# A change to a kernel

A Trainium2 kernel in raw Bass. Each change is traced through the code before it is run; then its result is given, and at the end why.

## The inputs

From the reference program:

~~~python
D_MODEL = 1024
BATCH = 1
SEQ = 512
DEPTH = 2
DEC_BATCH = 8
DEC_SEQ = 16
PAST_LEN = 1024
CHUNK = 64
N_EVEN = (DEPTH + 1) // 2
N_ODD = DEPTH // 2
H_A = 4
DK_A = 64
DV_A = 128
R_A = 16
GATE_NORM_A = 16.0
A_QK = H_A * DK_A
A_V = H_A * DV_A
H_B = 8
D_B = 64
B_W = H_B * D_B
BAND_CHUNKS = 8
WIN_B = BAND_CHUNKS * CHUNK
MAX_REL = 128
H_C = 16
D_C = 64
C_W = H_C * D_C
Q_BLOCK = 128
FOX_BIAS_INIT = 2.0
D_FF = 2816
EPS = 1e-6
E_IN = 2 * A_QK + 2 * A_V + R_A + 3 * B_W
O_IN = 3 * C_W + H_C
kernel_name = "hybrid_streaming_gla_band_fox_macaron"
_drawn_inputs = setup_inputs
def setup_inputs(seed: int = 0) -> dict:
    key = jax.random.key(seed)
    ks = iter(jax.random.split(key, 32))
    def nrm(shape, scale):
        return jax.random.normal(next(ks), shape, jnp.float32) * scale
    lb = min(WIN_B, PAST_LEN)
    return {
        "x_prompt": nrm((BATCH, SEQ, D_MODEL), 1.0),
        "x_sample": nrm((DEC_BATCH, DEC_SEQ, D_MODEL), 1.0),
        "state_gla": nrm((N_EVEN, DEC_BATCH, H_A, DK_A, DV_A), 0.5),
        "cache_band_k": nrm((N_EVEN, DEC_BATCH, lb, H_B, D_B), 1.0),
        "cache_band_v": nrm((N_EVEN, DEC_BATCH, lb, H_B, D_B), 1.0),
        "cache_fox_k": nrm((N_ODD, DEC_BATCH, PAST_LEN, H_C, D_C), 1.0),
        "cache_fox_v": nrm((N_ODD, DEC_BATCH, PAST_LEN, H_C, D_C), 1.0),
        "cache_fox_logf": jax.nn.log_sigmoid(FOX_BIAS_INIT + nrm((N_ODD, DEC_BATCH, PAST_LEN, H_C), 1.0)),
        "norm_g": 1.0 + nrm((DEPTH, 3, D_MODEL), 0.05),
        "ffn_w_gu": nrm((DEPTH, 2, D_MODEL, 2 * D_FF), D_MODEL ** -0.5),
        "ffn_w_down": nrm((DEPTH, 2, D_FF, D_MODEL), D_FF ** -0.5),
        "even_w_in": nrm((N_EVEN, D_MODEL, E_IN), D_MODEL ** -0.5),
        "gla_w_alpha_up": nrm((N_EVEN, R_A, A_QK), R_A ** -0.5),
        "gla_b_alpha": nrm((N_EVEN, A_QK), 0.1),
        "gla_norm_g": 1.0 + nrm((N_EVEN, DV_A), 0.05),
        "band_rel_bias": nrm((N_EVEN, H_B, 2 * MAX_REL + 1), 0.5),
        "even_w_out": nrm((N_EVEN, A_V + B_W, D_MODEL), (A_V + B_W) ** -0.5),
        "odd_w_in": nrm((N_ODD, D_MODEL, O_IN), D_MODEL ** -0.5),
        "fox_b_f": FOX_BIAS_INIT + nrm((N_ODD, H_C), 0.1),
        "odd_w_out": nrm((N_ODD, C_W, D_MODEL), C_W ** -0.5),
        "final_norm_g": 1.0 + nrm((D_MODEL,), 0.05),
    }
def setup_inputs(seed=0):
    import zlib
    import numpy as np
    out = dict(_drawn_inputs(seed))
    spreads = {}
    factors = {}
    for name, (base, spread) in spreads.items():
        noise = np.random.default_rng([zlib.crc32(name.encode()), seed]).standard_normal(out[name].shape)
        drawn = base * np.exp(spread * noise) if base else spread * noise
        out[name] = __import__('jax').numpy.asarray(drawn.astype(out[name].dtype))
    for name, factor in factors.items():
        out[name] = (out[name] * factor).astype(out[name].dtype)
    return out
~~~

## The kernel

This version passes the check below. Parts that the changes do not touch are left out, as marked.

~~~python
import numpy as np
import concourse.bass as bass
from concourse import mybir
from contextlib import ExitStack
F32 = mybir.dt.float32
F32R = mybir.dt.float32r
BF16 = mybir.dt.bfloat16
I32 = mybir.dt.int32
ALU = mybir.AluOpType
ACT = mybir.ActivationFunctionType
P = 128
D_MODEL, SEQ, DEC_BATCH, DEC_SEQ, PAST = 1024, 512, 8, 16, 1024
T = SEQ + DEC_BATCH * DEC_SEQ
TT = T // P
KT = D_MODEL // P
HALF = T // 2
D_FF = 2816
# ... lines 18 to 21 left out
R_A = 16
# ... lines 23 to 25 left out
SLAB = 16 * P
NEG = -1e30
LOWEST = -3e38
RSQRT_SEED = 1597463007.0
FF_TILES = D_FF // P
GROUPS = ((0, 6), (6, 14), (14, 22))
# ... lines 32 to 38 stand in the diff
OUT_SLABS = 4
MIX_SLABS = 1 + IN_SLABS + TOK_SLABS + OUT_SLABS
IN_UNITS = 1 + 2 * IN_SLABS + 4 * TOK_SLABS
# ... lines 42 to 44 left out
def plan():
    out, slab, unit, norm, side = [], 0, 0, 0, 0
    for kind, index in (("ffn", 0), ("even", 0), ("ffn", 1), ("ffn", 2), ("odd", 0), ("ffn", 3)):
        out.append(dict(kind=kind, index=index, slab=slab, unit=unit, norm=norm, side=side,
                        next_side=side if kind == "ffn" else 1 - side))
# ... lines 50 to 54 left out
def trunk_program(nc, ins, outs):
    PLAN, _, UNITS, NORMS = plan()
# ... lines 57 to 59 left out
    at_w = at_x + KT * T * 4
# ... lines 61 to 64 left out
    at_g = at_a + 40 * T * 4
    at_acc = at_g + 4 * T * 4
    at_c = at_acc + T * 4
    def place(name, shape, dt, at):
        return nc.alloc_sbuf_tensor_at(name, shape, dt, offset=at)
    x_res = place("x_res", [P, KT, T], F32, at_x)
    xn = [(place(f"xn_hi{e}", [P, KT, T], F32R, at_in[e]), place(f"xn_lo{e}", [P, KT, T], F32R, at_in[e] + KT * T * 4))
          for e in range(2)]
    at_xs, at_ffh = (at_a, at_a + 16 * T * 4), (at_a + 24 * T * 4, at_a)
    hid = [(place(f"h_hi{e}", [P, 8, T], F32R, at_ffh[e]), place(f"h_lo{e}", [P, 8, T], F32R, at_ffh[e] + 8 * T * 4))
# ... lines 75 to 88 stand in the diff
        size = int(np.prod(shape[1:])) * (2 if dt == BF16 else 4)
        t = place(name, shape, dt, c_at[0])
        c_at[0] += (size + 31) // 32 * 32
# ... lines 92 to 113 left out
    at_dead = (c_at[0] + 63) // 64 * 64
# ... lines 115 to 121 left out
    chunk_last = const("chunk_last", [P, 2, 16])
    at_e = (c_at[0] + 63) // 64 * 64
    end = nc.sbuf_usable_end
# ... lines 125 to 143 stand in the diff
    va = place("va", [P, TT, 512], F32, at_h + 8 * tile_b)
    qb = place("qb", [P, 4, T], F32, at_h + 12 * tile_b)
    kb = place("kb", [P, 4, T], F32, at_h + 16 * tile_b)
    vb = place("vb", [P, TT, 512], F32, at_h + 20 * tile_b)
# ... lines 148 to 192 left out
    ps = ctx.enter_context(nc.psum_tensor("ps", [P, 8, 512], F32))
# ... lines 194 to 197 left out
    def halves(ap):
        return ap.rearrange("p (a c) -> p a c", a=2)
# ... lines 200 to 203 left out
    def row_of(t, j, lo=0, hi=None):
# ... lines 205 to 208 left out
    def sem(name):
        if name not in made:
            made[name] = ctx.enter_context(nc.semaphore(name))
        return made[name]
    x_loaded = [sem(f"x_loaded{i}") for i in range(KT // 2)]
    gains_loaded, consts_loaded = sem("gains_loaded"), sem("consts_loaded")
    raw_loaded = [sem("raw_loaded0"), sem("raw_loaded1")]
    hi_done, lo_done = sem("hi_done"), sem("lo_done")
    unit_ready, unit_free = sem("unit_ready"), sem("unit_free")
    silu_done, h_hi_done, h_lo_done = sem("silu_done"), sem("h_hi_done"), sem("h_lo_done")
    sq_done, acc_done = sem("sq_done"), sem("acc_done")
    rs_step, diag_done = sem("rs_step"), sem("diag_done")
    stats_ready, y_done, xn_hi_done, xn_lo_done = sem("stats_ready"), sem("y_done"), sem("xn_hi_done"), sem("xn_lo_done")
    prod_done, logit_done = sem("prod_done"), sem("logit_done")
# ... lines 223 to 230 stand in the diff
    def slab_src(ph, kind, s):
        k = ph["index"]
        mix = 0 if ph["kind"] == "even" else 1
        src = {"up_a": ins["w_up"][k], "down_a": ins["w_down_a"][k], "up_b": ins["w_up"][k],
               "down_b": ins["w_down_b"][k], "in": ins["w_in"][mix], "out": ins["w_out"][mix]}[kind]
        return src[bass.ds(s, 1)].rearrange("o p c -> p (o c)"), src.shape[2]
    RAW_COUNT, HI_COUNT, UP_BEFORE = [], [], []
    for ph in PLAN:
        for n in range(FFN_SLABS if ph["kind"] == "ffn" else MIX_SLABS):
            at_ = n
            up = False
            mixed = False
            if ph["kind"] == "ffn":
                for g_, (lo, hi) in enumerate(GROUPS):
                    if at_ < hi - lo + KT:
                        up, mixed = at_ < hi - lo, at_ >= hi - lo and g_ == 1
# ... lines 247 to 253 stand in the diff
    def load_slabs(sp, ph, kind, first, count, n0):
        for s in range(count):
            src, width = slab_src(ph, kind, first + s)
            n = n0 + s
            sp.wait_ge(lo_done, n - 1)
            sp.dma_start(w_raw[:, n % 2, 0:width], src).then_inc(raw_loaded[n % 2], 16)
    def load_ffn(sp, ph):
        f, n = ph["index"], ph["slab"]
        for g_, (lo, hi) in enumerate(GROUPS):
            for t in range(lo, hi):
# ... lines 264 to 270 stand in the diff
                raw, loaded = w_raw[:, n % 2, :], raw_loaded[n % 2]
                if g_ == 0:
                    sp.dma_start(raw[:, 0:6 * P], ins["w_down_a"][f, d, :, 0:6 * P]).then_inc(loaded, 16)
                elif g_ == 1:
                    sp.dma_start(raw[:, 0:6 * P], ins["w_down_a"][f, d, :, 6 * P:]).then_inc(loaded, 16)
                    sp.dma_start(raw[:, 6 * P:8 * P], ins["w_down_b"][f, d, :, 0:2 * P]).then_inc(loaded, 16)
                else:
                    sp.dma_start(raw[:, 0:8 * P], ins["w_down_b"][f, d, :, 2 * P:]).then_inc(loaded, 16)
                n += 1
    def small_load(sp, ph):
        n = ph["slab"]
        sp.wait_ge(lo_done, n - 1)
        dst = w_raw[:, n % 2, 0:KT * P].rearrange("p (k c) -> p k c", c=P)[:, :, 0:R_A]
        sp.dma_start(dst, ins["w_small"][0 if ph["kind"] == "even" else 1]).then_inc(raw_loaded[n % 2], 16)
    def hi_next(i, step, u, n0, units_before, cols=SLAB):
# ... lines 286 to 290 left out
    def lo_next(pool, n, slot, cols=SLAB, up_before=None):
# ... lines 292 to 295 left out
    def mm_tile(unit, slot, tile0, kts, a_hi, a_lo, before_k=None):
# ... lines 297 to 318 left out
        for _ in range(3):
# ... lines 320 to 348 left out
        bank = 2 * ((q0 + 1) % 4)
# ... lines 350 to 355 left out
        bank = 2 * ((q0 + 1) % 4)
# ... lines 357 to 361 left out
        bank = 2 * ((q0 + 1) % 4)
# ... lines 363 to 383 left out
        hi, lo = xn[side]
# ... lines 385 to 401 left out
    def sq_act(act, m, u, sq_base):
# ... lines 403 to 408 left out
        nc.scalar.activation(gate[:, u % 2, :], row_of(x_res, m), ACT.Square).then_inc(sq_done, 1)
    def clear_sum(dve):
        nc.vector.memset(sq_sum[:, :], 0.0).then_inc(acc_done, 1)
    def up_at(ph, t):
        g_ = [lo <= t < hi for lo, hi in GROUPS].index(True)
        return ph["index"] * FF_TILES + t, ph["slab"] + t + KT * g_, g_
# ... lines 415 to 432 stand in the diff
        blocks, first = xs[ph["side"]]
        if name == "P5":
            return first
        j = ("P1", "P2", "P3", "P7", "P6", "P4").index(name)
        return blocks[0][:, j, :, :], blocks[1][:, j, :, :]
    def xs_act(act, ph, m, pos, between=None):
        r, b = ph["norm"], ph["side"]
        (hi, lo), (t_hi, t_lo) = xs[b]
        g_col = gains[:, r * KT + m:r * KT + m + 1]
        h0, s0 = hi_before(ph, pos), sum_before(ph, pos)
# ... lines 443 to 452 left out
        r, hi = ph["norm"], xs[ph["side"]][0][0]
# ... lines 454 to 460 left out
        hi = xs[ph["side"]][0][0]
# ... lines 462 to 469 left out
    def xs_dve(dve, ph, m, pos, between=None, scaled=None):
        scaled = prod[:, 0, :] if scaled is None else scaled
        r = ph["norm"]
        (hi, lo), (t_hi, t_lo) = xs[ph["side"]]
        g_col = gains[:, r * KT + m:r * KT + m + 1]
        h0, s0, l0 = hi_before(ph, pos), sum_before(ph, pos), lo_before(ph, pos)
        if m < 4:
            if m >= 2 or ph["index"]:
                dve.wait_ge(xs_lo_done, l0 - 2 if m else l0)
            nc.vector.tensor_tensor(out=x_diff(m), in0=x_res[:, m, HALF:T], in1=x_res[:, m, 0:HALF],
                                    op=ALU.subtract).then_inc(xs_sum, 1)
            dve.wait_ge(xs_hi_done, h0 + 1)
            nc.vector.scalar_tensor_tensor(out=lo[:, 0, m, :], in0=x_res[:, m, 0:HALF], scalar=g_col,
                                           in1=hi[:, 0, m, :].bitcast(F32), op0=ALU.mult,
                                           op1=ALU.subtract).then_inc(xs_lo_done, 1)
            dve.wait_ge(xs_hi_done, h0 + 2)
            nc.vector.scalar_tensor_tensor(out=t_lo[:, m, :], in0=x_diff(m), scalar=g_col,
                                           in1=t_hi[:, m, :].bitcast(F32), op0=ALU.mult,
                                           op1=ALU.subtract).then_inc(xs_lo_done, 1)
# ... lines 489 to 494 stand in the diff
                                       scalar=minus_gains[:, r * KT + a:r * KT + a + 1], in1=scaled[:, HALF:T],
                                       op0=ALU.mult, op1=ALU.add).then_inc(xs_sum, 1)
        dve.wait_ge(xs_sum, s0 + 1)
        nc.vector.scalar_tensor_tensor(out=x_sums[:, 1, :], in0=x_res[:, a, 0:HALF],
                                       scalar=gains[:, r * KT + a:r * KT + a + 1], in1=x_sums[:, 0, :],
                                       op0=ALU.mult, op1=ALU.add).then_inc(xs_sum, 1)
# ... lines 501 to 509 stand in the diff
        nc.vector.tensor_tensor(out=lo[:, 3:6, a, :], in0=x_sums[:, :, :], in1=hi[:, 3:6, a, :].bitcast(F32),
                                op=ALU.subtract).then_inc(xs_lo_done, 1)
# ... lines 512 to 551 stand in the diff
        if not given:
            act.wait_ge(raw_loaded[n % 2], RAW_COUNT[n])
# ... lines 554 to 615 stand in the diff
            pe.wait_ge(evicted, 7 * u + READ_AT[name])
    def ffn_stats(pe, ph):
        r = ph["norm"]
# ... lines 619 to 639 left out
    def ffn_norm_dve(dve, ph):
        r = ph["norm"]
        dve.wait_ge(stats_ready, r + 1)
        rs_chain(dve, ps[:, STATS_BANK, 0:TT], 0, TT, RS_NORM0[r])
# ... lines 644 to 649 left out
    def ffn_inv_act(act, ph):
        act.wait_ge(stats_spread, ph["index"] + 1)
        nc.scalar.activation(inv_rms[:, :], flat(STATS_BANK, 2, T), ACT.Copy).then_inc(inv_ready, 1)
    stats_spread = sem("stats_spread")
    def ffn_pe(pe, ph):
        h_hi, h_lo = hid[ph["side"]]
        def product(t, name):
            u, n, g_ = up_at(ph, t)
            first = t == 0
# ... lines 659 to 678 stand in the diff
                if first:
                    xs_wait(pe, ph, name, k)
                cols = slice(k * P, (k + 1) * P)
                for i, (w_part, x_part) in enumerate(((wb_hi, x_hi), (wb_hi, x_lo), (wb_lo, x_hi))):
                    last = nc.tensor.matmul(ps[:, bank, 0:HALF], w_part[:, slot, cols], x_part[:, k, :],
                                            start=k == 0 and i == 0, stop=k == 3 and i == 2)
            last.then_inc(product_done, 1)
        for g_, (lo, hi) in enumerate(GROUPS):
# ... lines 687 to 693 stand in the diff
            n0, q0 = down_at(ph, g_)
            u_last = up_at(ph, hi - 1)[0]
            hb = ph["index"] * FF_TILES + lo
# ... lines 697 to 705 stand in the diff
                        (lambda k: pe.wait_ge(h_lo_done, hb + k + 1)) if d == 0 else None).then_inc(unit_ready, 1)
    def ffn_act(act, ph):
        h_hi, h_lo = hid[ph["side"]]
        f0 = ph["index"] * FF_TILES
        nxt = PLAN[PLAN.index(ph) + 1] if ph is not PLAN[-1] else None
        def gate_silu(t):
            u = f0 + t
            act.wait_ge(gate_ready, u + 1)
            nc.scalar.activation(gate[:, t % 2, :], gate[:, t % 2, :], ACT.Silu).then_inc(silu_done, 1)
        def hidden_hi(t, lo):
            act.wait_ge(prod_done, f0 + t + 1)
            nc.scalar.activation(h_hi[:, t - lo, :], prod[:, t % 2, :], ACT.Copy).then_inc(h_hi_done, 1)
        for g_, (lo, hi) in enumerate(GROUPS):
            n0, q0 = down_at(ph, g_)
            cols = (hi - lo) * P
            for t in range(lo, hi):
# ... lines 722 to 755 stand in the diff
            follow = (nxt, 0) if last else (ph, hi)
            blocks = not last or (nxt is not None and nxt["kind"] == "ffn")
# ... lines 758 to 772 left out
    def block_free(ph, g_):
        if ph["unit"] + KT * g_ == 0:
            return None, 0
        return unit_ready, ph["unit"] + KT * g_
    def ffn_pool(pool, ph):
        nxt = PLAN[PLAN.index(ph) + 1] if ph is not PLAN[-1] else None
        for g_, (lo, hi) in enumerate(GROUPS):
# ... lines 780 to 788 stand in the diff
                plain_lo_step(pool, ph, hi, "A11")
            elif nxt is not None and nxt["kind"] == "ffn":
                plain_lo_step(pool, nxt, 0, "A11")
            elif nxt is not None:
# ... lines 793 to 801 left out
        nc.vector.memset(own_head[64:P, 1:2], 1.0).then_inc(masks_cast, 1)
    def ffn_dve(dve, ph):
# ... lines 804 to 822 stand in the diff
                                    in1=h_hi[:, t - lo, :].bitcast(F32), op=ALU.subtract).then_inc(h_lo_done, 1)
        def hidden(t):
            dve.wait_ge(evicted, 7 * (f0 + t) + 7)
            dve.wait_ge(silu_done, f0 + t + 1)
            nc.vector.tensor_tensor(out=prod[:, t % 2, :], in0=prod[:, t % 2, :], in1=gate[:, t % 2, :],
                                    op=ALU.mult).then_inc(prod_done, 1)
        for g_, (lo, hi) in enumerate(GROUPS):
            n0, q0 = down_at(ph, g_)
            if ph["index"] == 0 and g_ == 1:
                dve.wait_ge(masks_cast, 3)
            for t in range(lo, hi):
# ... lines 834 to 876 stand in the diff
            r = ph["norm"] + 1
            follow = (nxt, 0) if last else (ph, hi)
            blocks = not last or (nxt is not None and nxt["kind"] == "ffn")
# ... lines 880 to 926 left out
        n0, q0 = m["fm"]
# ... lines 928 to 937 left out
        for lo, hi in fm_runs(ph):
# ... lines 939 to 947 left out
        n0, q0 = m["tok"]
# ... lines 949 to 966 left out
        n0, q0 = mix_at(ph)["out"]
# ... lines 968 to 978 left out
        n0, q0 = m["small"]
        hi_next(0, 2, 0, n0, q0)
        n0, q0 = m["fm"]
# ... lines 982 to 986 left out
        n0, q0 = m["tok"]
# ... lines 988 to 993 left out
    def out_act(act, ph):
        n0, q0 = mix_at(ph)["out"]
        r = ph["norm"] + 1
        (band if ph["kind"] == "even" else fox).slab_space(act, (n0 + 1) % 2)
        nxt = PLAN[PLAN.index(ph) + 1]
        for m in range(KT):
            if m % 2 == 0 and m < KT - 2:
                hi_next(0, 8, m // 2, n0, q0 + m)
# ... lines 1002 to 1007 stand in the diff
        n0 = ph["slab"]
        lo_next(pool, n0 + 1, (n0 + 1) % 2)
# ... lines 1010 to 1020 left out
    def proj_dve(dve, ph, small, fm_tiles, tok_dst, own):
# ... lines 1022 to 1024 left out
        n0, q0 = m["fm"]
        for j, (dst, tile, scale) in enumerate(fm_tiles):
# ... lines 1027 to 1033 left out
        n0, q0 = m["tok"]
        for s in range(TOK_SLABS):
            dst = tok_dst(s)
# ... lines 1037 to 1042 left out
    def out_dve(dve, ph):
        n0, q0 = mix_at(ph)["out"]
        nxt = PLAN[PLAN.index(ph) + 1]
        r = nxt["norm"]
        clear_sum(dve)
# ... lines 1048 to 1053 stand in the diff
                first_blocks_dve(dve, nxt, 0, m - 4)
    BAND_ORDER = dict(
        pe=("sS0", "sTa0 S0 sTc0 sVa0 S1 sS1 T0 sVc0 T1 S2 sX0 sTa1 T2 V0 S3 T3 sTc1 sVa1 T4 sS0+ T5 V1 sVc1 T6 V2 sX1 "
                   "T7 V3"),
        act=("sE0", "sCa0 sCc0 E0 E1 E2 C0 E3 C1 sE1 sH0 E4 C2 sCa1 E5 C3 sCc1 E6 C4 E7 C5 C6 W C7 sE0+ sH1 H"),
        dve=("sM0", "M0 M1 R0 M2 R1 M3 sM1 sO0 R2 M4 R3 M5 sL0 R4 M6 R5 M7 R6 R7 sM0+ sO1 sL1 L"),
        pool=("sQ0", "sQ1 sQ0+ N0 N1 N2 N3 N4 N5 N6 N7"))
# ... lines 1061 to 1067 left out
    class Attention:
        def __init__(self, tag, pairs, cached, q, k, v, out0, out, masked, order, tiles, loads):
# ... lines 1070 to 1076 left out
            two = lambda n: [s(n + "0"), s(n + "1")]
# ... lines 1078 to 1397 left out
        unit = lambda n: flat(2 * ((q + n) % 4), 2, 1024)
# ... lines 1399 to 1433 left out
        c0 = tt % 2 * 256
# ... lines 1435 to 1664 left out
        bank = lambda k: 2 * ((q + k) % 4)
# ... lines 1666 to 1724 left out
    def _(sp):
        sp.dma_start(gains[:, :], ins["gains"]).then_inc(gains_loaded, 16)
# ... lines 1727 to 1735 stand in the diff
            sp.dma_start(dst[tuple(slice(None) for _ in dst.shape)], ins[name]).then_inc(consts_loaded, 16)
        for ph in PLAN:
# ... lines 1738 to 1806 left out
    def _(pool):
        plain_lo_step(pool, PLAN[0], 0, "A11")
        for ph in PLAN:
# ... lines 1810 to 1825 left out
    def _(act):
        act.wait_ge(raw_first, 16)
        plain_hi_step(act, PLAN[0], 0, "A11", given=True)
        act.wait_ge(gains_loaded, 16)
        two = lambda m: prod[:, m % 2, :]
        def square(m):
            nc.scalar.activation(first_squares[:, m, :], x_res[:, m, :], ACT.Square).then_inc(sq_done, 1)
        for m in range(4):
# ... lines 1834 to 1841 stand in the diff
            xs_first(act, PLAN[0], m, two(m), 0)
            square(m)
# ... lines 1844 to 1849 left out
        for ph in PLAN:
# ... lines 1851 to 1867 left out
    def _(dve):
# ... lines 1869 to 1878 left out
        for ph in PLAN:
# ... lines 1880 to 1917 left out
        for ph in PLAN:
# ... lines 1919 to 2009 left out
    ins = {k: nc.dram_tensor("in_" + k, v.shape, mybir.dt.from_np(v.dtype), kind="ExternalInput").ap()
           for k, v in arrays.items()}
# ... lines 2012 to 2031 left out
    return tuple(np.ascontiguousarray(t) for t in out)
~~~

## The check

Each version is built for the chip and then run in the instruction-level simulator with its race detector on. The run must end, and the outputs must be finite and agree with the reference within bounds. A version can fail by a data race, a semaphore race, a deadlock, NaN or inf, wrong values, a read of memory that it has not written, or a refusal by the build. The simulator fills memory that was never written with NaN and refuses most reads of bytes that still belong to an earlier tile.

## Change 1, to the kernel above

~~~diff
--- before.py
+++ after.py
@@ -32,7 +32,8 @@
 FFN_SLABS = FF_TILES + KT * len(GROUPS)
 FFN_UNITS = KT * len(GROUPS)
 BLOCK = 4 * P
-PRODUCTS = ("P1", "P5", "P2", "P3", "P6", "P7", "P4")
+PRODUCTS = ("P1", "P5", "P2", "P6", "P7", "P3", "P4")
+SLOTS = ("P1", "P2", "P5", "P3", "P7", "P6", "P4")
 AT_PRODUCT = {name: i + 1 for i, name in enumerate(PRODUCTS)}
 IN_SLABS = 8
 TOK_SLABS = 4
@@ -75,14 +76,14 @@
            for e in range(2)]
     first_squares = place("first_squares", [P, KT, T], F32, at_ffh[0])
     y_out = place("y_out", [P, KT, T], F32, at_in[0])
-    w_raw = place("w_raw", [P, 2, SLAB], F32, at_w)
+    w_raw = place("w_raw", [P, 6, SLAB], F32, at_w)
     w_hi = place("w_hi", [P, 2, SLAB], F32R, at_w + 2 * SLAB * 4)
     w_lo = place("w_lo", [P, 2, SLAB], F32R, at_w + 4 * SLAB * 4)
     wb_hi = place("wb_hi", [P, 7, BLOCK], F32R, at_w + 2 * SLAB * 4)
     wb_lo = place("wb_lo", [P, 7, BLOCK], F32R, at_w + 4 * SLAB * 4)
-    sum_y = place("sum_y", [P, BLOCK], F32, at_w + 4 * SLAB * 4 + 7 * BLOCK * 4)
-    gate = place("gate", [P, 2, T], F32, at_g)
-    prod = place("prod", [P, 2, T], F32, at_g + 2 * T * 4)
+    gate_prod = place("gate_prod", [P, 4, T], F32, at_g)
+    gate, prod = gate_prod[:, 0:2, :], gate_prod[:, 2:4, :]
+    rows = gate_prod[:, :, :].rearrange("p a (h c) -> p (a h) c", c=HALF)
     sq_sum = place("sq_sum", [P, T], F32, at_acc)
     c_at = [at_c]
     def const(name, shape, dt=F32):
@@ -125,19 +126,18 @@
     tile_b = T * 4
     at_inv = (end - tile_b) // 64 * 64
     inv_rms = place("inv_rms", [P, T], F32, at_inv)
+    AT_X, AT_Z = 15, 23
     xs = [[(place(f"xs_hi{e}", [P, 6, 4, HALF], F32R, at_xs[e]),
             place(f"xs_lo{e}", [P, 6, 4, HALF], F32R, at_xs[e] + 12 * tile_b)),
            (place(f"xt_hi{e}", [P, 4, HALF], F32R, at_e), place(f"xt_lo{e}", [P, 4, HALF], F32R, at_e + 2 * tile_b))]
           for e in range(2)]
-    sum_z = place("sum_z", [P, BLOCK], F32, at_e + 4 * tile_b)
-    sum_x = place("sum_x", [P, BLOCK], F32, at_e + 4 * tile_b + BLOCK * 4 + 3 * HALF * 4)
-    dead_y = place("dead_y", [P, BLOCK], F32, at_dead)
-    assert at_dead + BLOCK * 4 <= at_e
-    part = place("part", [P, 3, HALF], F32, at_e + 4 * tile_b + BLOCK * 4)
-    x_sums = place("x_sums", [P, 3, HALF], F32, at_e + 4 * tile_b + BLOCK * 4)
+    sum_yy = place("sum_yy", [P, 2, BLOCK], F32, at_e + 4 * tile_b)
+    part = place("part", [P, 3, HALF], F32, at_e + 4 * tile_b + 2 * BLOCK * 4)
+    x_sums = place("x_sums", [P, 3, HALF], F32, at_e + 4 * tile_b + 2 * BLOCK * 4)
+    arena = w_raw[:, :, :].rearrange("p s (b c) -> p (s b) c", c=BLOCK)
+    assert at_e + 4 * tile_b + 2 * BLOCK * 4 + 3 * HALF * 4 <= at_inv
     def x_diff(m):
         return x_sums[:, m % 2, :]
-    assert at_e + 4 * tile_b + 2 * BLOCK * 4 + 3 * HALF * 4 <= at_inv
     qa = place("qa", [P, 2, T], F32, at_h)
     ka = place("ka", [P, 2, T], F32, at_h + 2 * tile_b)
     ag = place("ag", [P, 4, T], F32, at_h + 4 * tile_b)
@@ -223,8 +223,8 @@
     y_stored, masks_cast = sem("y_stored"), sem("masks_cast")
     plain_hi, sum_hi, plain_lo, sum_lo, sum_done = (
         sem(n) for n in ("plain_hi", "sum_hi", "plain_lo", "sum_lo", "sum_done"))
-    product_done, first_copied, second_lo, evicted, gate_ready = (
-        sem(n) for n in ("product_done", "first_copied", "second_lo", "evicted", "gate_ready"))
+    product_done, first_copied, pair_hi, pair_lo, evicted, gate_ready = (
+        sem(n) for n in ("product_done", "first_copied", "pair_hi", "pair_lo", "evicted", "gate_ready"))
     inv_ready, x_updated = sem("inv_ready"), sem("x_updated")
     xs_sum_hi = sem("xs_sum_hi")
     xs_sum, xs_hi_done, xs_lo_done, raw_first = sem("xs_sum"), sem("xs_hi_done"), sem("xs_lo_done"), sem("raw_first")
@@ -247,7 +247,7 @@
                         break
                     at_ -= hi - lo + KT
             k = len(RAW_COUNT)
-            RAW_COUNT.append((RAW_COUNT[k - 2] if k >= 2 else 0) + (32 if mixed else 16))
+            RAW_COUNT.append((RAW_COUNT[k - 2] if k >= 2 else 0) + (32 if mixed or up else 16))
             UP_BEFORE.append(UP_BEFORE[k - 1] + up if k else int(up))
     def hi_count(n):
         return n + 1 - UP_BEFORE[n]
@@ -264,7 +264,10 @@
                 if n >= 2:
                     sp.wait_ge(lo_done, n - 1)
                 if n:
-                    sp.dma_start(w_raw[:, n % 2, :], ins["w_up"][f, t]).then_inc(raw_loaded[n % 2], 16)
+                    sp.dma_start(w_raw[:, n % 2, 0:2 * BLOCK], ins["w_up"][f, t, :, 2 * BLOCK:]
+                                 ).then_inc(raw_loaded[n % 2], 16)
+                    sp.dma_start(w_raw[:, n % 2, 2 * BLOCK:], ins["w_up"][f, t, :, 0:2 * BLOCK]
+                                 ).then_inc(raw_loaded[n % 2], 16)
                 n += 1
             for d in range(KT):
                 sp.wait_ge(lo_done, n - 1)
@@ -415,18 +418,20 @@
     def down_at(ph, g_):
         return ph["slab"] + GROUPS[g_][1] + KT * g_, ph["unit"] + KT * g_
     def slot_of(ph, name):
-        j = PRODUCTS.index(name)
+        j = SLOTS.index(name)
         return j if ph["slab"] % 2 == 0 else (j + 4) % 7
+    def slots_of(ph, name):
+        j = slot_of(ph, name)
+        return slice(j, j + 2)
     def last_product_in(ph, n):
         slots = (0, 1) if n % 2 == 0 else (4, 5)
         return max(AT_PRODUCT[p] for p in PRODUCTS if slot_of(ph, p) in slots)
+    def raw_block(n, name):
+        return 4 * (n % 2) + ("A21", "A22", "A11", "A12").index(name)
     def raw_part(n, name):
-        c0 = ("A11", "A12", "A21", "A22").index(name) * BLOCK
-        return w_raw[:, n % 2, c0:c0 + BLOCK]
-    SUM_AT = {"S1": 1, "S2": 2, "S4": 3, "S3": 4}
-    SUM_LO_AT = {"S1": 1, "S4": 2, "S2": 3, "S3": 4}
-    PLAIN_AT = {"A11": 1, "A12": 2, "A22": 3}
-    SUMS = {"S1": sum_x, "S2": sum_y, "S3": sum_x, "S4": sum_z}
+        return arena[:, raw_block(n, name), :]
+    def blocks(a, b):
+        return arena[:, a:b + 1:b - a, :]
     OF_PRODUCT = {"P1": "A11", "P2": "A12", "P3": "S4", "P4": "A22", "P5": "S1", "P6": "S2", "P7": "S3"}
     IN_PRODUCT = {w: p for p, w in OF_PRODUCT.items()}
     def xs_of(ph, name):
@@ -489,6 +494,9 @@
             return
         a = m - 4
         dve.wait_ge(xs_lo_done, l0)
+        dve.wait_ge(xs_hi_done, h0 + 2)
+        nc.vector.tensor_tensor(out=lo[:, 1:3, a, :], in0=halves(scaled), in1=hi[:, 1:3, a, :].bitcast(F32),
+                                op=ALU.subtract).then_inc(xs_lo_done, 1)
         dve.wait_ge(xs_sum, sum_before(ph, 0))
         dve.wait_ge(xs_hi_done, h0 + 1)
         nc.vector.scalar_tensor_tensor(out=x_sums[:, 0, :], in0=x_res[:, a, HALF:T],
@@ -501,9 +509,6 @@
         dve.wait_ge(xs_sum, s0 + 2)
         nc.vector.tensor_tensor(out=x_sums[:, 2, :], in0=scaled[:, 0:HALF], in1=x_sums[:, 1, :],
                                 op=ALU.subtract).then_inc(xs_sum, 1)
-        dve.wait_ge(xs_hi_done, h0 + 2)
-        nc.vector.tensor_tensor(out=lo[:, 1:3, a, :], in0=halves(scaled), in1=hi[:, 1:3, a, :].bitcast(F32),
-                                op=ALU.subtract).then_inc(xs_lo_done, 1)
         if between:
             between()
         dve.wait_ge(xs_sum_hi, 4 * ph["index"] + a + 1)
@@ -512,40 +517,66 @@
     def xs_wait(pe, ph, name, k):
         m = k if name in ("P1", "P5") else k + 4
         pe.wait_ge(xs_lo_done, 16 * ph["index"] + 2 * m + (1 if name in ("P1", "P2", "P3") else 2))
-    def sum_buffer(ph, name):
-        return dead_y if name == "S2" and ph is PLAN[-1] else SUMS[name]
-    def sum_step(dve, ph, t, name):
+    def sum_first(dve, ph, t):
         u, n, _ = up_at(ph, t)
-        free = 4 * u + {"S1": SUM_LO_AT["S3"] - 4, "S2": SUM_LO_AT["S2"] - 4, "S4": SUM_LO_AT["S4"] - 4,
-                        "S3": SUM_LO_AT["S1"]}[name]
-        if free > 0:
-            dve.wait_ge(sum_lo, free)
-        x, y = sum_x[:, :], sum_buffer(ph, "S2")[:, :]
-        if name == "S1":
-            dve.wait_ge(raw_loaded[n % 2], RAW_COUNT[n])
-            a, b, op = raw_part(n, "A21"), raw_part(n, "A22"), ALU.add
-        elif name == "S2":
-            dve.wait_ge(sum_done, 4 * u + SUM_AT["S1"])
-            a, b, op = x, raw_part(n, "A11"), ALU.subtract
-        elif name == "S3":
-            a, b, op = raw_part(n, "A11"), raw_part(n, "A21"), ALU.subtract
-        else:
-            dve.wait_ge(sum_done, 4 * u + SUM_AT["S2"])
-            a, b, op = raw_part(n, "A12"), y, ALU.subtract
-        nc.vector.tensor_tensor(out=sum_buffer(ph, name)[:, :], in0=a, in1=b, op=op).then_inc(sum_done, 1)
-    def sum_lo_step(dve, ph, t, name):
+        dve.wait_ge(raw_loaded[n % 2], RAW_COUNT[n])
+        if u:
+            dve.wait_ge(pair_lo, u)
+            dve.wait_ge(sum_done, 3 * u - 1)
+        nc.vector.tensor_tensor(out=arena[:, AT_X, :], in0=raw_part(n, "A21"), in1=raw_part(n, "A22"),
+                                op=ALU.add).then_inc(sum_done, 1)
+    def sum_two(dve, ph, t):
         u, n, _ = up_at(ph, t)
-        slot = slot_of(ph, IN_PRODUCT[name])
-        dve.wait_ge(sum_hi, 4 * u + SUM_LO_AT[name])
-        nc.vector.tensor_tensor(out=wb_lo[:, slot, :], in0=sum_buffer(ph, name)[:, :],
-                                in1=wb_hi[:, slot, :].bitcast(F32), op=ALU.subtract).then_inc(sum_lo, 1)
-    def sum_hi_step(act, ph, t, name, used=None, count=0):
+        dve.wait_ge(sum_done, 3 * u + 1)
+        if u:
+            dve.wait_ge(sum_lo, 2 * u - 1)
+        nc.vector.tensor_tensor(out=sum_yy[:, :, :], in0=blocks(raw_block(n, "A11"), AT_X),
+                                in1=blocks(raw_block(n, "A21"), raw_block(n, "A11")),
+                                op=ALU.subtract).then_inc(sum_done, 1)
+    def sum_last(dve, ph, t):
         u, n, _ = up_at(ph, t)
-        slot = slot_of(ph, IN_PRODUCT[name])
-        act.wait_ge(sum_done, 4 * u + SUM_AT[name])
+        dve.wait_ge(sum_done, 3 * u + 2)
+        if u:
+            dve.wait_ge(sum_lo, 2 * u)
+        nc.vector.tensor_tensor(out=arena[:, AT_Z, :], in0=raw_part(n, "A12"), in1=sum_yy[:, 1, :],
+                                op=ALU.subtract).then_inc(sum_done, 1)
+    def pair_hi_step(act, ph, t, used=None, count=0):
+        u, n, _ = up_at(ph, t)
+        act.wait_ge(sum_done, 3 * u + 1)
         if used is not None:
             act.wait_ge(used, count)
-        nc.scalar.activation(wb_hi[:, slot, :], sum_buffer(ph, name)[:, :], ACT.Copy).then_inc(sum_hi, 1)
+        nc.scalar.activation(wb_hi[:, slots_of(ph, "P2"), :], blocks(raw_block(n, "A12"), AT_X),
+                             ACT.Copy).then_inc(pair_hi, 1)
+    def pair_lo_step(dve, ph, t):
+        u, n, _ = up_at(ph, t)
+        two = slots_of(ph, "P2")
+        dve.wait_ge(pair_hi, u + 1)
+        nc.vector.tensor_tensor(out=wb_lo[:, two, :], in0=blocks(raw_block(n, "A12"), AT_X),
+                                in1=wb_hi[:, two, :].bitcast(F32), op=ALU.subtract).then_inc(pair_lo, 1)
+    def two_hi_step(act, ph, t, used=None, count=0):
+        u, n, _ = up_at(ph, t)
+        act.wait_ge(sum_done, 3 * u + 2)
+        if used is not None:
+            act.wait_ge(used, count)
+        nc.scalar.activation(wb_hi[:, slots_of(ph, "P7"), :], sum_yy[:, :, :], ACT.Copy).then_inc(sum_hi, 1)
+    def two_lo_step(dve, ph, t):
+        u, n, _ = up_at(ph, t)
+        two = slots_of(ph, "P7")
+        dve.wait_ge(sum_hi, 2 * u + 1)
+        nc.vector.tensor_tensor(out=wb_lo[:, two, :], in0=sum_yy[:, :, :],
+                                in1=wb_hi[:, two, :].bitcast(F32), op=ALU.subtract).then_inc(sum_lo, 1)
+    def last_hi_step(act, ph, t, used=None, count=0):
+        u, n, _ = up_at(ph, t)
+        act.wait_ge(sum_done, 3 * u + 3)
+        if used is not None:
+            act.wait_ge(used, count)
+        nc.scalar.activation(wb_hi[:, slot_of(ph, "P3"), :], arena[:, AT_Z, :], ACT.Copy).then_inc(sum_hi, 1)
+    def last_lo_step(dve, ph, t):
+        u, n, _ = up_at(ph, t)
+        slot = slot_of(ph, "P3")
+        dve.wait_ge(sum_hi, 2 * u + 2)
+        nc.vector.tensor_tensor(out=wb_lo[:, slot, :], in0=arena[:, AT_Z, :], in1=wb_hi[:, slot, :].bitcast(F32),
+                                op=ALU.subtract).then_inc(sum_lo, 1)
     def plain_hi_step(act, ph, t, name, used=None, count=0, given=False):
         u, n, _ = up_at(ph, t)
         slot = slot_of(ph, IN_PRODUCT[name])
@@ -554,62 +585,48 @@
         if used is not None:
             act.wait_ge(used, count)
         nc.scalar.activation(wb_hi[:, slot, :], raw_part(n, name), ACT.Copy).then_inc(plain_hi, 1)
-    def plain_lo_step(pool, ph, t, name):
+    def plain_lo_step(pool, ph, t, name, at_count=0):
         u, n, _ = up_at(ph, t)
         slot = slot_of(ph, IN_PRODUCT[name])
-        pool.wait_ge(plain_hi, 3 * u + PLAIN_AT[name])
+        pool.wait_ge(plain_hi, 2 * u + (1 if name == "A11" else 2))
         if name == "A22":
-            pool.wait_ge(sum_done, 4 * u + 4)
-            pool.wait_ge(second_lo, u + 1)
+            pool.wait_ge(sum_done, 3 * u + 3)
+            pool.wait_ge(pair_lo, u + 1)
+        if at_count:
+            pool.wait_ge(product_done, at_count)
         nc.gpsimd.tensor_tensor(out=wb_lo[:, slot, :], in0=raw_part(n, name), in1=wb_hi[:, slot, :].bitcast(F32),
                                 op=ALU.subtract).then_inc(lo_done if name == "A22" else plain_lo, 1)
-    def second_lo_step(dve, ph, t):
-        u, n, _ = up_at(ph, t)
-        slot = slot_of(ph, "P2")
-        dve.wait_ge(plain_hi, 3 * u + PLAIN_AT["A12"])
-        nc.vector.tensor_tensor(out=wb_lo[:, slot, :], in0=raw_part(n, "A12"), in1=wb_hi[:, slot, :].bitcast(F32),
-                                op=ALU.subtract).then_inc(second_lo, 1)
+    def sums_late(ph, t):
+        return t == 0 and ph is PLAN[-1]
     def first_blocks_dve(dve, ph, t, step):
+        if sums_late(ph, t):
+            return
         if step == 0:
-            sum_step(dve, ph, t, "S1")
+            sum_first(dve, ph, t)
         elif step == 1:
-            sum_step(dve, ph, t, "S2")
+            sum_two(dve, ph, t)
         else:
-            sum_step(dve, ph, t, "S4")
-            sum_lo_step(dve, ph, t, "S1")
-            second_lo_step(dve, ph, t)
+            sum_last(dve, ph, t)
+            pair_lo_step(dve, ph, t)
     def first_blocks_act(act, ph, t, used, count):
         plain_hi_step(act, ph, t, "A11", used, count)
-        sum_hi_step(act, ph, t, "S1", used, count)
-        plain_hi_step(act, ph, t, "A12", used, count)
+        if not sums_late(ph, t):
+            pair_hi_step(act, ph, t, used, count)
     def late_blocks_dve(dve, ph, t):
-        sum_lo_step(dve, ph, t, "S4")
-        sum_lo_step(dve, ph, t, "S2")
-        sum_step(dve, ph, t, "S3")
-        sum_lo_step(dve, ph, t, "S3")
+        if sums_late(ph, t):
+            pair_lo_step(dve, ph, t)
+            sum_two(dve, ph, t)
+            sum_last(dve, ph, t)
+        two_lo_step(dve, ph, t)
+        last_lo_step(dve, ph, t)
     def late_blocks_act(act, ph, t, used, count):
-        sum_hi_step(act, ph, t, "S4", used, count)
-        sum_hi_step(act, ph, t, "S2", used, count)
-        sum_hi_step(act, ph, t, "S3", used, count)
-    FIRST_BANK = tuple(0 if hi - lo == 8 else 4 for lo, hi in GROUPS)
-    STATS_BANK = (FIRST_BANK[0] + 6) % 8
-    def bank_of(ph, t, name):
-        g_ = up_at(ph, t)[2]
-        return (FIRST_BANK[g_] + 7 * (t - GROUPS[g_][0]) + PRODUCTS.index(name)) % 8
-    READ_AT = {"P2": 1, "P6": 2, "P3": 4, "P7": 5, "P5": 6, "P4": 7}
-    def bank_read(pe, u, j):
-        name = PRODUCTS[j]
-        if name == "P1":
-            pe.wait_ge(first_copied, u + 1)
-        else:
-            pe.wait_ge(evicted, 7 * u + READ_AT[name])
-    FIRST_BANK = tuple(0 if hi - lo == 8 else 4 for lo, hi in GROUPS)
-    def bank_of(ph, t, name):
-        g_ = up_at(ph, t)[2]
-        return (FIRST_BANK[g_] + 7 * (t - GROUPS[g_][0]) + PRODUCTS.index(name)) % 8
-    READ_AT = {"P2": 1, "P6": 2, "P3": 4, "P7": 5, "P5": 6, "P4": 7}
-    def bank_read(pe, u, j):
-        name = PRODUCTS[j]
+        two_hi_step(act, ph, t, used, count)
+        last_hi_step(act, ph, t, used, count)
+    STATS_BANK = 6
+    READ_AT = {"P2": 2, "P6": 2, "P5": 4, "P7": 5, "P3": 7, "P4": 7}
+    def bank_of(name):
+        return PRODUCTS.index(name)
+    def bank_read(pe, u, name):
         if name == "P1":
             pe.wait_ge(first_copied, u + 1)
         else:
@@ -659,20 +676,19 @@
             w = OF_PRODUCT[name]
             if w == "A11":
                 pe.wait_ge(plain_lo, u + 1)
-            elif w == "A12":
-                pe.wait_ge(second_lo, u + 1)
             elif w == "A22":
                 pe.wait_ge(lo_done, n + 1)
+            elif w in ("A12", "S1"):
+                pe.wait_ge(pair_lo, u + 1)
             else:
-                pe.wait_ge(sum_lo, 4 * u + SUM_LO_AT[w])
-            i = 7 * (t - GROUPS[g_][0]) + PRODUCTS.index(name)
-            if i >= 8:
-                bank_read(pe, *divmod(7 * ph["index"] * FF_TILES + 7 * t + PRODUCTS.index(name) - 8, 7))
+                pe.wait_ge(sum_lo, 2 * u + (2 if w == "S4" else 1))
+            bank = bank_of(name)
+            if t > GROUPS[g_][0]:
+                bank_read(pe, u - 1, name)
             elif ph["unit"] + KT * g_:
-                pe.wait_ge(unit_free, ph["unit"] + KT * g_ - 3 + min(i // 2 + FIRST_BANK[g_] // 2, 3))
+                pe.wait_ge(unit_free, ph["unit"] + KT * g_ - 3 + bank // 2)
             if t == 0 and name == "P4":
                 pe.wait_ge(inv_ready, ph["index"] + 1)
-            bank = bank_of(ph, t, name)
             x_hi, x_lo = xs_of(ph, name)
             slot = slot_of(ph, name)
             for k in range(4):
@@ -687,7 +703,7 @@
             for t in range(lo, hi):
                 for name in PRODUCTS:
                     product(t, name)
-                    if t == 0 and name == ("P3" if ph["norm"] else "P5"):
+                    if t == 0 and name == ("P6" if ph["norm"] else "P5"):
                         ffn_stats(pe, ph)
                     elif t == 0 and name == "P7":
                         ffn_spread(pe, ph)
@@ -697,9 +713,8 @@
             for d in range(KT):
                 pe_slab_start(pe, n0 + d)
                 if d < 4:
-                    for bank in (2 * d, 2 * d + 1):
-                        i = max(i for i in range(7 * (hi - lo) - 8, 7 * (hi - lo)) if (FIRST_BANK[g_] + i) % 8 == bank)
-                        bank_read(pe, u_last - (hi - lo - 1) + i // 7, i % 7)
+                    for name in PRODUCTS[2 * d:2 * d + 2]:
+                        bank_read(pe, u_last, name)
                 else:
                     pe.wait_ge(unit_free, q0 + d - 3)
                 mm_tile((q0 + d) % 4, (n0 + d) % 2, 0, hi - lo, h_hi, h_lo,
@@ -722,34 +737,33 @@
                 u = f0 + t
                 more = t + 1 < hi
                 plain_hi_step(act, ph, t, "A22", *(block_free(ph, g_) if t == lo else (product_done, 7 * u)))
+                if t > lo:
+                    gate_silu(t - 1)
                 act.wait_ge(product_done, 7 * u + AT_PRODUCT["P1"])
                 if u:
                     act.wait_ge(evicted, 7 * (u - 1) + 2)
                 if t == 0:
                     act.wait_ge(xs_lo_done, 16 * (ph["index"] + 1))
-                nc.scalar.activation(part[:, 0, :], ps[:, bank_of(ph, t, "P1"), 0:HALF],
-                                     ACT.Copy).then_inc(first_copied, 1)
+                nc.scalar.activation(part[:, 0, :], ps[:, bank_of("P1"), 0:HALF], ACT.Copy).then_inc(first_copied, 1)
                 if more:
                     plain_hi_step(act, ph, t + 1, "A11", product_done, 7 * u + AT_PRODUCT["P1"])
                 if t > lo:
                     hidden_hi(t - 1, lo)
                 if more:
-                    sum_hi_step(act, ph, t + 1, "S1", product_done, 7 * u + AT_PRODUCT["P5"])
-                    plain_hi_step(act, ph, t + 1, "A12", product_done, 7 * u + AT_PRODUCT["P2"])
+                    pair_hi_step(act, ph, t + 1, product_done, 7 * u + AT_PRODUCT["P2"])
                 else:
                     hi_slab(n0, cols, product_done, 7 * u + last_product_in(ph, n0))
                 if t == 0:
                     ffn_norm_act(act, ph)
                 if more:
-                    sum_hi_step(act, ph, t + 1, "S4", product_done, 7 * u + AT_PRODUCT["P3"])
-                    sum_hi_step(act, ph, t + 1, "S2", product_done, 7 * u + AT_PRODUCT["P6"])
+                    two_hi_step(act, ph, t + 1, product_done, 7 * u + AT_PRODUCT["P7"])
                 if t == 0:
                     ffn_inv_act(act, ph)
-                gate_silu(t)
                 if more:
-                    sum_hi_step(act, ph, t + 1, "S3", product_done, 7 * u + AT_PRODUCT["P7"])
+                    last_hi_step(act, ph, t + 1, product_done, 7 * u + AT_PRODUCT["P3"])
                 else:
                     hi_slab(n0 + 1, cols, product_done, 7 * u + last_product_in(ph, n0 + 1))
+                    gate_silu(t)
             hidden_hi(hi - 1, lo)
             last = g_ == len(GROUPS) - 1
             r = ph["norm"] + 1
@@ -780,9 +794,10 @@
             n0, q0 = down_at(ph, g_)
             cols = (hi - lo) * P
             for t in range(lo, hi):
-                plain_lo_step(pool, ph, t, "A22")
+                done = 7 * up_at(ph, t)[0]
+                plain_lo_step(pool, ph, t, "A22", done + AT_PRODUCT["P6"])
                 if t + 1 < hi:
-                    plain_lo_step(pool, ph, t + 1, "A11")
+                    plain_lo_step(pool, ph, t + 1, "A11", done + AT_PRODUCT["P7"])
             for d in range(KT):
                 lo_next(pool, n0 + d, (n0 + d) % 2, cols)
             if g_ < len(GROUPS) - 1:
@@ -804,19 +819,30 @@
         h_hi, h_lo = hid[ph["side"]]
         f0 = ph["index"] * FF_TILES
         nxt = PLAN[PLAN.index(ph) + 1] if ph is not PLAN[-1] else None
-        def bank(t, name):
-            return ps[:, bank_of(ph, t, name), 0:HALF]
-        def take(t, name, step, dst, src, of):
+        def bank(name):
+            return ps[:, bank_of(name), 0:HALF]
+        def banks(a, b):
+            a, b = bank_of(a), bank_of(b)
+            return ps[:, a:b + 1:b - a, 0:HALF]
+        def gate_part(t):
             u = f0 + t
-            assert step == READ_AT[name] or name == "P5" and step == 3
+            dve.wait_ge(evicted, 7 * u + (6 if t == hi_of(t) - 1 else 7))
+            nc.vector.tensor_tensor(out=gate[:, t % 2, :], in0=gate[:, t % 2, :], in1=inv_rms[:, :],
+                                    op=ALU.mult).then_inc(gate_ready, 1)
+        def hi_of(t):
+            return GROUPS[up_at(ph, t)[2]][1]
+        def take_last_two(t):
+            u, e = f0 + t, t % 2
+            dve.wait_ge(product_done, 7 * u + AT_PRODUCT["P4"])
+            dve.wait_ge(evicted, 7 * u + 5)
+            nc.vector.tensor_tensor(out=rows[:, 2 * e + 1:2 * e + 5:3, :], in0=part[:, 1:3, :], in1=banks("P3", "P4"),
+                                    op=ALU.add).then_inc(evicted, 2)
+        def take_last_apart(t, name):
+            u, e = f0 + t, t % 2
             dve.wait_ge(product_done, 7 * u + AT_PRODUCT[name])
-            if of is None:
-                dve.wait_ge(first_copied, u + 1)
-            else:
-                dve.wait_ge(evicted, 7 * u + of)
-            nc.vector.tensor_tensor(out=dst, in0=src, in1=bank(t, name), op=ALU.add).then_inc(evicted, 1)
-        def up_first(t):
-            take(t, "P4", 7, prod[:, t % 2, 0:HALF], part[:, 1, :], 5)
+            dve.wait_ge(evicted, 7 * u + 5)
+            dst, src = ((rows[:, 2 * e + 1, :], part[:, 1, :]) if name == "P3" else (rows[:, 2 * e + 4, :], part[:, 2, :]))
+            nc.vector.tensor_tensor(out=dst, in0=src, in1=bank(name), op=ALU.add).then_inc(evicted, 1)
         def hidden_lo(t, lo):
             dve.wait_ge(h_hi_done, f0 + t + 1)
             nc.vector.tensor_tensor(out=h_lo[:, t - lo, :], in0=prod[:, t % 2, :],
@@ -834,43 +860,48 @@
                 u = f0 + t
                 more = t + 1 < hi
                 if t > lo:
-                    up_first(t - 1)
+                    take_last_two(t - 1)
+                    gate_part(t - 1)
+                if more:
+                    sum_first(dve, ph, t + 1)
+                    sum_two(dve, ph, t + 1)
+                if t > lo:
                     hidden(t - 1)
                 if more:
-                    sum_step(dve, ph, t + 1, "S1")
-                    sum_step(dve, ph, t + 1, "S2")
-                    sum_lo_step(dve, ph, t + 1, "S1")
-                if u >= 2:
-                    dve.wait_ge(prod_done, u - 1)
-                take(t, "P2", 1, gate[:, t % 2, 0:HALF], part[:, 0, :], None)
-                if t == 0:
-                    ffn_norm_dve(dve, ph)
+                    sum_last(dve, ph, t + 1)
                 if t > lo:
                     hidden_lo(t - 1, lo)
                 if more:
-                    sum_step(dve, ph, t + 1, "S4")
-                    second_lo_step(dve, ph, t + 1)
-                    sum_lo_step(dve, ph, t + 1, "S4")
+                    pair_lo_step(dve, ph, t + 1)
+                if u >= 2:
+                    dve.wait_ge(prod_done, u - 1)
+                    dve.wait_ge(h_lo_done, u - 1)
                 if u:
                     dve.wait_ge(evicted, 7 * u)
-                take(t, "P6", 2, part[:, 1, :], part[:, 0, :], None)
-                take(t, "P5", 3, part[:, 2, :], part[:, 1, :], 2)
-                take(t, "P3", 4, gate[:, t % 2, HALF:T], part[:, 2, :], 3)
+                dve.wait_ge(first_copied, u + 1)
+                dve.wait_ge(product_done, 7 * u + AT_PRODUCT["P6"])
+                e = t % 2
+                nc.vector.tensor_tensor(out=rows[:, 2 * e:2 * e + 5:4, :],
+                                        in0=part[:, 0, :].unsqueeze(1).broadcast_to([P, 2, HALF]),
+                                        in1=banks("P2", "P6"), op=ALU.add).then_inc(evicted, 2)
+                if t == 0:
+                    ffn_norm_dve(dve, ph)
+                dve.wait_ge(product_done, 7 * u + AT_PRODUCT["P7"])
+                dve.wait_ge(evicted, 7 * u + 2)
+                nc.vector.tensor_tensor(out=part[:, 1:3, :],
+                                        in0=rows[:, 2 * e + 4, :].unsqueeze(1).broadcast_to([P, 2, HALF]),
+                                        in1=banks("P5", "P7"), op=ALU.add).then_inc(evicted, 2)
+                dve.wait_ge(evicted, 7 * u + 4)
+                nc.vector.tensor_tensor(out=rows[:, 2 * e + 5, :], in0=part[:, 1, :], in1=bank("P7"),
+                                        op=ALU.add).then_inc(evicted, 1)
+                if more:
+                    two_lo_step(dve, ph, t + 1)
+                    last_lo_step(dve, ph, t + 1)
                 if t == 0:
                     dve.wait_ge(inv_ready, ph["index"] + 1)
-                dve.wait_ge(evicted, 7 * u + 4)
-                nc.vector.tensor_tensor(out=gate[:, t % 2, :], in0=gate[:, t % 2, :], in1=inv_rms[:, :],
-                                        op=ALU.mult).then_inc(gate_ready, 1)
-                if more:
-                    sum_step(dve, ph, t + 1, "S3")
-                    sum_lo_step(dve, ph, t + 1, "S2")
-                take(t, "P7", 5, part[:, 1, :], part[:, 1, :], 3)
-                if u >= 2:
-                    dve.wait_ge(h_lo_done, u - 1)
-                take(t, "P5", 6, prod[:, t % 2, HALF:T], part[:, 1, :], 5)
-                if more:
-                    sum_lo_step(dve, ph, t + 1, "S3")
-            up_first(hi - 1)
+            take_last_apart(hi - 1, "P3")
+            gate_part(hi - 1)
+            take_last_apart(hi - 1, "P4")
             hidden(hi - 1)
             hidden_lo(hi - 1, lo)
             last = g_ == len(GROUPS) - 1
@@ -1002,6 +1033,8 @@
             if m == KT - 1:
                 first_blocks_act(act, nxt, 0, unit_ready, q0 + KT - 1)
             act.wait_ge(unit_free, q0 + m + 1)
+            if m == KT - 1 and sums_late(nxt, 0):
+                pair_hi_step(act, nxt, 0, unit_ready, q0 + KT)
             xs_act(act, nxt, m, m, (lambda: late_blocks_act(act, nxt, 0, unit_ready, q0 + KT)) if m == KT - 1 else None)
             sq_act(act, m, m % 2, (KT * r, SQ_STEPS * (r - 1)))
     def proj_pool(pool, ph):
@@ -1048,6 +1081,9 @@
         for m in range(KT):
             add_dve(dve, m, m + q0, (q0 + m) % 4, 1.0)
             dve.wait_ge(unit_free, m + q0 + 1)
+            if m == KT - 1 and sums_late(nxt, 0):
+                dve.wait_ge(unit_ready, q0 + KT)
+                sum_first(dve, nxt, 0)
             xs_dve(dve, nxt, m, m, (lambda: late_blocks_dve(dve, nxt, 0)) if m == KT - 1 else None)
             acc_dve(dve, m, m, (KT * r, SQ_STEPS * (r - 1)))
             if 4 <= m < KT - 1:
@@ -1727,9 +1763,10 @@
         def load_x(k):
             sp.dma_start(x_res[:, k:k + 2, :], ins["x"][:, k:k + 2, :]).then_inc(x_loaded[k // 2], 16)
         load_x(0)
-        sp.dma_start(w_raw[:, 0, 0:BLOCK], ins["w_up"][0, 0, :, 0:BLOCK]).then_inc(raw_first, 16)
+        sp.dma_start(w_raw[:, 0, 2 * BLOCK:3 * BLOCK], ins["w_up"][0, 0, :, 0:BLOCK]).then_inc(raw_first, 16)
         load_x(2)
-        sp.dma_start(w_raw[:, 0, BLOCK:], ins["w_up"][0, 0, :, BLOCK:]).then_inc(raw_loaded[0], 16)
+        sp.dma_start(w_raw[:, 0, 0:2 * BLOCK], ins["w_up"][0, 0, :, 2 * BLOCK:]).then_inc(raw_loaded[0], 16)
+        sp.dma_start(w_raw[:, 0, 3 * BLOCK:], ins["w_up"][0, 0, :, BLOCK:2 * BLOCK]).then_inc(raw_loaded[0], 16)
         load_x(4)
         load_x(6)
         for dst, name in consts:
@@ -1834,8 +1871,8 @@
             act.wait_ge(x_loaded[m // 2], 16)
             xs_act(act, PLAN[0], m, m)
             square(m)
-        sum_hi_step(act, PLAN[0], 0, "S1")
-        plain_hi_step(act, PLAN[0], 0, "A12")
+        act.wait_ge(raw_loaded[0], RAW_COUNT[0])
+        pair_hi_step(act, PLAN[0], 0)
         late_blocks_act(act, PLAN[0], 0, None, 0)
         for m in (4, 5):
             act.wait_ge(x_loaded[2], 16)
~~~

### Trace

1. Hunks in order.
- `PRODUCTS` is reordered and `SLOTS` added.
- `w_raw` becomes six slabs. `sum_y` goes; `gate_prod` and `rows` view the gate and product tiles by half rows.
- `AT_X, AT_Z = 15, 23` name blocks of `arena`. `sum_yy` replaces `sum_z`/`sum_x`, `part` and `x_sums` move, `dead_y` goes.
- `pair_hi`/`pair_lo` replace `second_lo`. Up slabs load in two DMAs, with `RAW_COUNT` 32.
- `raw_block`, `raw_part` and `blocks` re-index the raw blocks.
- `xs_dve` moves one `lo` subtraction earlier.
- Sum and split steps are paired, with `sums_late` for `PLAN[-1]`.
- Banks become fixed, `STATS_BANK = 6`, and PE waits are rewritten.
- ACT and DVE loops are reordered, and Pool's steps gain waits on `product_done`. `out_act`/`out_dve` gain late branches. The first loads move.

2. Arena geometry. `BLOCK` is 512 and `SLAB` 2048 elements, so a slab is 4 blocks and the arena has 24. Raw slots are blocks 0-3 and 4-7. `w_hi` starts at slab 2: slot 0 is blocks 8-11, slot 1 blocks 12-15. `w_lo` is 16-19 and 20-23. `wb_hi` is 8-14, `wb_lo` 16-22. Therefore `AT_X` (15) is the last quarter of `w_hi` slot 1, and `AT_Z` (23), the old `sum_y`, the last quarter of `w_lo` slot 1. Block 15 had no sum in it before; the new tenant needs an order against `w_hi` users.

3. Block arithmetic. For n even: A21=0, A22=1, A11=2, A12=3. `sum_two` takes blocks (2,15) minus (0,2), giving A11-A21 = S3 and X-A11 = S2. They go to slots of P7 and P6, adjacent in `SLOTS`; for odd slabs these are 1 and 2, and P2/P5 are 5 and 6. `blocks(3,15)` is 3:16:12 and for odd n 7:16:8, two blocks each. `sum_last` forms A12-S2 = S4 for P3. The values agree.

4. Loads. An up slab receives two halves, each 16, hence 32. Slab 0 receives `raw_first` plus two on `raw_loaded[0]`, also 32. `A11` at n=0 sits in block 2, where `2 * BLOCK:3 * BLOCK` puts it. Steps that read wait for the full count, so no partial count is used.

5. Banks. P1=0, P5=1, P2=2, P6=3, P7=4, P3=5, P4=6. DVE's first pair reads banks 2,3 after P6; the second reads 1,4 after P7; the last reads 5,6 after P4. Each operation has one PSUM input and the other in SBUF, which the Trainium skill's PSUM page permits. For tile t+1, P5 waits evicted 4, P2/P6 wait 2, P7 waits 5, P3/P4 wait 7; P1 waits `first_copied`. Each bank has its last reader behind it. Stats use banks 6,7, and P4 at t=0 waits `inv_ready`. No collision here.

6. Values of evictions. With e=1, rows 2 and 6 get P1+P2 and P1+P6. `part[1]` = U2+P5 and `part[2]` = U2+P7. Row 7 = part1+P7, row 3 = part1+P3, row 6 = part2+P4. This is the same algebra as before. Counts are 2, 4, 5, 7, or 5, 6, 7 for the last tile, and `gate_part` waits 6 or 7 accordingly.

7. Does the reordered loop cycle? At t=1 PE's P3 needs evicted 7 of tile 0; DVE runs `take_last_two(0)` at the head of its t=1 turn, waiting only on tile 0. ACT's `gate_silu(0)` needs `gate_part(0)`, which follows directly. `pair_lo_step(t+1)` needs `pair_hi`, which needs `sum_first` and P2 of t, both earlier. `two_lo`/`last_lo` need ACT after P7 and P3. At the last tile, `take_last_apart` precedes the silu. No cycle appears.

8. Who else uses block 15 when `sum_first` writes it? Inside an FFN, down slabs are at most 8P = 1024 columns wide, so slot 1 uses blocks 12,13 only. Mixer slabs after the small first one are the full 16P. FFN has 22+24 = 46 slabs and a mixer 1+8+4+4 = 17. Phases start at slabs 0, 46, 63, 109, 155, 172. The last FFN (172) follows out slabs 168-171, and 171 is odd, slot 1, read until unit 8. `sums_late` waits `unit_ready, q0 + KT` there, so that one is covered.

9. The FFN at slab 63 follows out slabs 59-62. Slab 61 is odd, slot 1, blocks 12-15 and 20-23. Four slabs serve eight units, two each (`hi_next(0, 8, m // 2, n0, q0 + m)` on even m), so slab 61 serves m=4 and m=5. Each takes 8 weight tiles of 128; the pair covers all 16, and the second, m=5, takes columns 1024-2047, blocks 14 and 15. `sums_late` is false here, so `first_blocks_dve(dve, nxt, 0, m - 4)` at m=4 calls `sum_first`, which writes block 15.

10. Is the m=5 matmul ordered before that write? DVE has passed `add_dve` for m=4 and `unit_free, m + q0 + 1`, i.e. unit m=4 only. `sum_first` waits `raw_loaded` for slab 63, whose DMA waits `lo_done` 62: Pool has made slab 61's low part, which says nothing of PE reading it. `pair_lo` and `sum_done` refer to the earlier FFN. ACT at m=4 awaits only units before q0+4 for the next slab and `unit_free` q0+5; its `q0 + KT - 1` wait comes at m=7. No printed line brings unit m=5's completion to DVE.

11. Was it ordered before? The old step 0 wrote the private `sum_x`, and `sum_y` (block 23) was written at step 1, after `add_dve` for m=5 had waited for that unit. The new `sum_last` on block 23 at m=6 is still behind it. Only `AT_X` moved ahead by one unit. The body of the out matmul loop is left out, but any order of two units over one slab leaves block 15 to be read by m=4 or m=5; only if m=4 took the upper half would this close, contrary to the ascending tile layout.

12. Remaining places: `sum_yy` is rewritten by `sum_two` after `sum_lo` 2u-1 (its split), `AT_Z` after 2u, `AT_X` after `pair_lo` and the prior `sum_two`. A22's Pool step waits `sum_done` and `pair_lo` before freeing the raw slot. The moved `xs_dve` subtraction keeps its `xs_hi_done` wait. These hold.

13. Weighing: arithmetic, banks and counts hold. The fault expected is an unordered DVE write of `arena[:, AT_X, :]` against PE's read of `w_hi` slot 1 for out unit m=5, before the FFN at slab 63. The odd mixer escapes through `sums_late`. A race detector should report it, even if PE normally runs ahead. The residual doubt is the unseen matmul loop and waits inside the omitted helpers.

Verdict before the run: it fails with a data race (chance of passing: 22 in 100).

### Result

The version failed with a data race.

~~~text
RaceCondition: Single-core race (core 0)
WRITE(w_raw_60) without proper synchronization with prior op READ(w_hi_61) which is PE instruction #5216, but this WRITE is only synchronized with PE instructions through #5188.
Prior Instruction I-16825 :  PE Matmult out=[dt.float32@ps_set+1536:[[4096, 128], [1, 320]]] in=[dt.float32r@xn_lo0_51_set+2880:[[5120, 128], [1, 320]], dt.float32r@w_hi_61_set+3584:[[4096, 128], [1, 128]]] start_tensor_calc=False stop_tensor_calc=False tile_size=(128, 128) tile_position=(0, 0) 
Current Instruction I-7455 : DVE TensorTensor wait:S[sum_done]>=65 out=[dt.float32@w_raw_60_set+7680:[[12288, 128], [1, 512]]] in=[dt.float32@w_raw_60_set+2048:[[12288, 128], [1, 512]], dt.float32@w_raw_60_set+2560:[[12288, 128], [1, 512]]] op=AluOpType.add  update:S[sum_done]++1
~~~

## Trying a fix

Steps 9 and 10 found this fault: DVE's `sum_first` (`sum_done` >= 65, so u = 22, slab 63) writes block 15 at `w_raw` +7680, while PE #5216 of out unit m=5 reads it as `w_hi` +3584. The call at m=4 in `out_dve` needs a wait for unit m=5, `unit_ready` at `q0 + 6`.

~~~diff
--- before.py
+++ after.py
@@ -1088,4 +1088,6 @@
             acc_dve(dve, m, m, (KT * r, SQ_STEPS * (r - 1)))
             if 4 <= m < KT - 1:
+                if m == 4:
+                    dve.wait_ge(unit_ready, q0 + 6)
                 first_blocks_dve(dve, nxt, 0, m - 4)
     BAND_ORDER = dict(
~~~

The wait puts every PE read of slab 61 before the write of block 15. Unit m=5 takes the banks that unit m=1 left and a slab already split for m=4, so it likely needs nothing that DVE does later, and no cycle should form. No count changes. The last FFN waits as well, harmlessly. The risk is a second fault behind the first, for instance where `x_sums` moved over attention tiles in left-out lines, or in the `sums_late` path. Chance of passing: 72 in 100.

The patched version passed the check.

The run confirms that the wait orders the write of block 15 behind out unit m=5 and that neither feared second fault shows in the check; the patched version was not run on a chip. It cures the fault, and gives up the overlap of `sum_first` with unit 5's matmuls. Before the last FFN the same wait is needless, since `first_blocks_dve` returns at once there; placing it under `not sums_late(nxt, 0)` would avoid that.

## Why change 1 failed

A write into bytes that alias a weight slot has to wait for the last unit that reads those bytes. Here two units share the slab, so the wait for the first does not cover the second. The slab load, `pair_lo` and `sum_done` concern other users. Before the change S1 went to a separate `sum_x`, outside the weight slots.

A chip would be exposed too: the Trainium skill's overview calls unsynchronised concurrent access to one memory a real hazard. Actual corruption was not run and depends on timing.

The trace in hindsight. Steps 8 to 10 decided it and hold. Step 11 left open whether the unseen out matmul loop gives m=4 the upper half; the race report, and the pass once the write waits for unit m=5, bear out the ascending order. Steps 9 to 11 rested on that omitted loop and on `add_dve`, whose body is not printed. The trace named no second fault, and the patched version showed none.

To carry over. When a scratch buffer moves into bytes that alias a weight slot, find the last matmul of the preceding phase that reads those bytes, and check that the first write is ordered after that unit, by a wait of its own or through a chain of waits, and not only after an earlier unit sharing the same slab.
